# A change to a kernel

A Trainium2 kernel in raw Bass. Each change is traced through the code before it is run; then its result is given, and at the end why.

## The inputs

From the reference program:

~~~python
D_MODEL = 1024
BATCH = 1
SEQ = 512
DEPTH = 2
DEC_BATCH = 8
DEC_SEQ = 1
PAST_LEN = 1024
PAGE_SIZE = 128
ROPE_THETA = 10000.0
LN_EPS = 1e-5
NEG_INF = -1e30
ALPHA = (2 * DEPTH) ** 0.25
BETA = (8 * DEPTH) ** -0.25
N_EVEN = (DEPTH + 1) // 2
N_ODD = DEPTH // 2
WINDOW = 128
SWA_HEADS = 8
SWA_KV_HEADS = 2
SWA_HEAD_DIM = 64
SWA_GROUP = SWA_HEADS // SWA_KV_HEADS
RET_HEADS = 8
RET_DK = 64
RET_DV = 64
RET_CHUNK = 128
SWA_Q_W = SWA_HEADS * SWA_HEAD_DIM
SWA_KV_W = SWA_KV_HEADS * SWA_HEAD_DIM
RET_QK_W = RET_HEADS * RET_DK
RET_V_W = RET_HEADS * RET_DV
EVEN_SPLITS = (SWA_Q_W, SWA_KV_W, SWA_KV_W, RET_QK_W, RET_QK_W, RET_V_W, RET_V_W)
EVEN_IN_W = SWA_Q_W + 2 * SWA_KV_W + 2 * RET_QK_W + 2 * RET_V_W
EVEN_OUT_W = SWA_Q_W + RET_V_W
MLA_HEADS = 8
MLA_Q_RANK = 256
MLA_KV_RANK = 128
MLA_NOPE = 64
MLA_ROPE = 32
MLA_V = 64
MLA_IN_W = MLA_Q_RANK + MLA_KV_RANK + MLA_ROPE
MLA_ROW_W = MLA_KV_RANK + MLA_ROPE
Q_BLOCK = 128
N_MEM = 256
MEM_HEADS = 4
MOE_TOP_K = 2
~~~

The reference program's inputs, by name, type and shape:

~~~text
x_prompt: float32 [1, 512, 1024]
x_sample: float32 [8, 1, 1024]
mem_prompt: float32 [1, 256, 1024]
cache_swa_k: float32 [1, 8, 128, 2, 64]
cache_swa_v: float32 [1, 8, 128, 2, 64]
state_ret: float32 [1, 8, 8, 64, 64]
cache_mla: float32 [1, 80, 128, 160]
page_table: int32 [8, 8]
cache_mem_k: float32 [2, 8, 256, 4, 64]
cache_mem_v: float32 [2, 8, 256, 4, 64]
w_in_even: float32 [1, 1024, 2816]
swa_sink: float32 [1, 8]
ret_gn_g: float32 [1, 512]
ret_gn_b: float32 [1, 512]
w_out_even: float32 [1, 1024, 1024]
w_in_odd: float32 [1, 1024, 416]
mla_q_norm: float32 [1, 256]
mla_kv_norm: float32 [1, 128]
w_uq: float32 [1, 256, 768]
w_uk: float32 [1, 128, 8, 64]
w_uv: float32 [1, 128, 8, 64]
w_out_odd: float32 [1, 512, 1024]
w_mem_q: float32 [2, 1024, 256]
w_mem_k: float32 [2, 1024, 256]
w_mem_v: float32 [2, 1024, 256]
w_mem_o: float32 [2, 256, 1024]
moe_w_group: float32 [2, 1024, 4]
moe_b_group: float32 [2, 4]
moe_w_router: float32 [2, 1024, 16]
moe_b_router: float32 [2, 16]
moe_w_in: float32 [2, 16, 1024, 512]
moe_w_out: float32 [2, 16, 256, 1024]
ln_g: float32 [2, 3, 1024]
ln_b: float32 [2, 3, 1024]
~~~

## The kernel

This version passes the check below. Parts that the changes do not touch are left out, as marked.

~~~python
from contextlib import ExitStack
import numpy as np
import concourse.bass as bass
from concourse import mybir
F32 = mybir.dt.float32
I32 = mybir.dt.int32
U32 = mybir.dt.uint32
ALU = mybir.AluOpType
ACT = mybir.ActivationFunctionType
AX = mybir.AxisListType
P = 128
D = 1024
KD = D // P
SEQ = 512
DB = 8
T = SEQ + DB
# ... lines 17 to 27 left out
SLOTS = 5
ARENA = 20944
PIECE = 2048
EXTRA_SLOTS = 4
LATE_SLOTS = 2
ALL_SLOTS = SLOTS + EXTRA_SLOTS + LATE_SLOTS
GROUP = 32
CAP = 3 * GROUP
SPILL = 2 * T // (CAP + 1)
BLOCKS_M = NE * CAP // P
NB = BLOCKS_M + SPILL
SCATTERED = (BLOCKS_M, BLOCKS_M - 2)
PER_SPILL = ((4, 5), (9, 11))
# ... lines 41 to 47 stand in the diff
    f = np.float32
    pos = np.concatenate([np.arange(SEQ), np.full(DB, PAST)]).astype(f)
    inv64 = (f(10000.0) ** (-np.arange(0, 64, 2, dtype=f) / f(64))).astype(f)
    ang = (pos[None, :] * inv64[:, None]).astype(f)
    cos, sin = np.cos(ang).astype(f), np.sin(ang).astype(f)
    cos_f = np.tile(cos, (4, 1))
    sin_f = np.concatenate([-sin, sin, -sin, sin], 0)
    inv32 = (f(10000.0) ** (-np.arange(0, 32, 2, dtype=f) / f(32))).astype(f)
    ang2 = (pos[:, None] * inv32[None, :]).astype(f)
    c2, s2 = np.cos(ang2).astype(f), np.sin(ang2).astype(f)
    tab = np.zeros((NT * P, 64), f)
    tab[:T] = np.concatenate([c2, c2, -s2, s2], 1)
    rope_t = tab.reshape(NT, P, 64).transpose(1, 0, 2)
    q = np.arange(P)[:, None]
    s = np.arange(2 * P)[None, :]
    band = np.where((q + P - s >= 0) & (q + P - s < P), 0.0, NEG).astype(f)
    h = np.arange(8, dtype=f)
    lg = np.log1p(-np.exp2(f(-5.0) - h)).astype(f)
    by_bank = [0, 2, 4, 6, 1, 3, 5, 7]
    i = np.arange(P, dtype=f)
    diff = i[None, :] - i[:, None]
    decay = np.where(diff[:, None, :] >= 0,
                     np.exp(np.maximum(diff, 0)[:, None, :] * lg[None, :, None]), 0.0) * 0.125
    hp = (2 * np.arange(4)[None, :] + (np.arange(P) // 64)[:, None])
    qdec = np.exp((i[None, None, :] + 1) * lg[hp][:, :, None])
    kdec = np.exp((P - 1 - i)[:, None] * lg[None, :]) * 0.125
    sdec = np.exp(P * lg[hp])
# ... lines 75 to 81 stand in the diff
    token = 4 * np.arange(2)[None, :, None] + np.arange(P)[:, None, None] // 32
    small[:, OWN:OWN + 16] = np.where(token == np.arange(DB)[None, None, :], 0.0, NEG).reshape(P, 16)
    small[:8, 24:32] = vmask
    small[:, 32:36] = iota4
    small[:, 36:44] = -0.5
    small[:, IOTA:IOTA + P] = i
# ... lines 88 to 93 stand in the diff
    route[:, 0] = i[:, None] < i[None, :]
    route[:, 1] = 1.0
    before = np.arange(NE)[None, :] < np.arange(NE)[:, None]
    route[:, 2:4] = before.reshape(1, 2, P)
    return {
        "c_ident": np.eye(P, dtype=f),
        "c_cos": cos_f.astype(f), "c_sin": sin_f.astype(f),
        "c_rope": np.ascontiguousarray(rope_t, f),
        "c_band": band,
        "c_decay": np.ascontiguousarray(decay.astype(f)[:, by_bank]), "c_qdec": qdec.astype(f), "c_small": small,
        "c_route": route, "c_zeros": np.zeros((P, D), f),
# ... lines 105 to 108 left out
def sliding_steps(n):
    out = [("S", 0), ("S", 1), ("W", 0)]
    for i in range(n):
        out += [("T", i)] + ([("S", i + 2)] if i + 2 < n else []) + [("W", i + 1), ("O", i)]
    return out
def latent_steps(n):
    out = [("S", 0), ("S", 1)]
    for i in range(n):
        out += ([("S", i + 2)] if i + 2 < n else []) + [("T", i)] + ([("O", i - 1)] if i else [])
    return out + [("O", n - 1)]
SWA_WEAVE = [[("qr", 1)], [("qr", 2)], [("qr", 3)], [("kr", 0)], [("kr", 1)], [("kr", 2)], [("kr", 3)],
             [("vr", 0)], []]
SWA_SAMPLE = [("kwT",), ("vr", 1), ("swS",), ("g", 0), ("swR",), ("g", 1), ("vgs",), ("swT",), ("swO",)]
# ... lines 122 to 143 stand in the diff
    if name in ("skT", "retG", "sU", "sO", "sOt"):
        return (name, *rest)
    return (*norm_of.get(name, (name, l)), *rest)
PAGE_PE = keys("""pcT.0 pcT.1 pcT.2 pcT.3 pcT.4 pS.0 pcT.5 row.0 pcT.6 pcT.7 pS.1 row.1 pT.0 pTn.0 pT.1 pTn.1 pO.0 pO.1 pOt""")
PAGE_ACT = keys("""pcT.1 pcT.3 pcT.5 pcT.6 exp.0 exp.1 pT.0 pTn.0 pT.1 pTn.1 pO.0 pO.1""")
PAGE_DVE = keys("""pcT.0 pcT.2 pcT.4 max.0 pcT.7 scale.0 max.1 scale.1""")
# ... lines 150 to 203 left out
def decoder_step(nc, io, outs):
# ... lines 205 to 209 left out
    W = []
# ... lines 211 to 219 left out
    for i, last in enumerate(ein_last):
# ... lines 221 to 226 left out
    for l in range(DEPTH):
# ... lines 228 to 246 left out
        for e in range(NE):
            first, last = first_block(e), last_block(e)
# ... lines 249 to 260 left out
    for n, (name, src, shape, last) in enumerate(W):
# ... lines 262 to 266 left out
        before = held.setdefault(slot, [])
# ... lines 268 to 271 left out
    with ExitStack() as ctx:
        def sb(name, shape, dt=F32):
            return ctx.enter_context(nc.sbuf_tensor(name, shape, dt))
# ... lines 275 to 277 left out
        ring = sb("ring", [P, SLOTS, PIECE])
        x = sb("x", [P, NT, D])
        xT = sb("xT", [P, KD, T])
        oT = xT
        ident = sb("ident", [P, P])
        cosf = sb("cosf", [P, T])
        sinf = sb("sinf", [P, T])
        rope_t = sb("rope_t", [P, NT, 64])
# ... lines 286 to 292 stand in the diff
        slot_dest = sb("slot_dest", [P, NB], U32)
        spill = sb("spill", [1, 1 + SPILL], I32)
        lnb = sb("lnb", [P, 2, D])
        mkT = sb("mkT", [P, DEPTH, 2, 256])
        mv = sb("mv", [P, DEPTH, 2, 256])
        wr = sb("wr", [P, DEPTH, KD, 32])
        rb = sb("rb", [P, DEPTH, 20])
        ptab = sb("ptab", [1, 64], I32)
        pbuf = sb("pbuf", [P, 2, 1024])
        pT = sb("pT", [P, 2, 1024])
        rowmax = sb("rowmax", [P, 2, 4])
        negmax = sb("negmax", [P, 2, 4])
        rowsum = sb("rowsum", [P, 2, 4])
        sinke = sb("sinke", [P, 2, 4])
        sinkb = sb("sinkb", [P, 8])
        sinkr = sb("sinkr", [64, 1])
        st = sb("st", [P, 32])
# ... lines 310 to 315 left out
        at = [0]
        def part(*dims, at0=None):
            n = int(np.prod(dims))
            o = at[0] if at0 is None else at0
            if at0 is None:
                at[0] += n
                assert at[0] <= ARENA, at[0]
            v = arena[:, o:o + n]
            names = "abcde"[:len(dims)]
            if len(dims) > 1:
                v = v.rearrange("p (" + " ".join(names) + ") -> p " + " ".join(names),
                                **{c: d for c, d in zip(names, dims)})
            return v
        qaT = part(4, T)
        kaD = part(2, T)
        qrT = part(4, T)
        krT = part(4, T)
        v_tok = part(NT, 640)
        g_s = part(NT, 512)
# ... lines 335 to 343 stand in the diff
        gng = lnb[:, :, 0:512]
        mk = (part(2, 256, at0=4 * T), cosf[:, 0:512].rearrange("p (a b) -> p a b", a=2))
        Kw = part(8, P)
        Vw = part(8, P)
        early_ln = part(2, D, at0=at[0] - 16 * P)
        early_ln_end = at[0]
        ka_tok = part(P)
        ks_tok = part(512)
# ... lines 352 to 354 left out
        soT = part(4, 8)
        o_swa = (lnb[:, :, 512:1024], part(2, 512))
        o_swa_s = part(4, 8)
        qas = soT
        Ss = pT[:, :, :].rearrange("p a (b c) -> p (a b c)", b=2).rearrange("p (b j e) -> p b j e", b=8, j=4)
        mem_tok = pbuf
        memF = (part(KD, 256, at0=0), pT[:, :, :].rearrange("p a (k q) -> p (a k) q", q=256))
        at[0] = 0
# ... lines 363 to 371 left out
        at[0] = 0
# ... lines 373 to 392 left out
        ex = part(2, 256)
# ... lines 394 to 407 left out
        at[0] = 0
# ... lines 409 to 433 left out
        krp = part(16, P, at0=qn_at)
        srow = [part(1032, at0=0), part(1032, at0=qr_at - 512)]
        pTn = part(2, P, at0=1032)
        ctx_row = part(2, P, at0=1288)
        qr_rep = part(8, P, at0=768)
        pTp = pT[:, :, :].rearrange("p a (g r) -> p a g r", g=NPAGE)
# ... lines 440 to 446 stand in the diff
                 "x_out", "x_stored", "half_hidden", "q_wide_zero", "q_wide_ready", "states_out", "tokens_ready", "sq_done", "qrS_zero", "oin_ready", "qrtok_ready"]
        s = {n: sem(n) for n in names}
        pair_full = [sem(f"pair_full{i}") for i in range(4)]
# ... lines 450 to 460 left out
        def pair(key):
            return PS[:, J[key] % 4, :]
        def full(eng, key):
            n = J[key]
            eng.wait_ge(pair_full[n % 4], n // 4 + 1)
        def free(ins, key):
            ins.then_inc(pair_free[J[key] % 4], 1)
# ... lines 468 to 475 left out
        def wview(name):
# ... lines 477 to 481 left out
            elif slot < SLOTS + EXTRA_SLOTS:
                at_ = ARENA - (SLOTS + EXTRA_SLOTS - slot) * PIECE
                v = arena[:, at_:at_ + size]
            else:
                at_ = (slot - SLOTS - EXTRA_SLOTS) * PIECE
# ... lines 487 to 522 left out
        def _(sp):
# ... lines 524 to 529 left out
            def released(n):
                last = W[n][3]
                if last[0] == "moeH half":
                    sp.wait_ge(s["half_hidden"], BLOCKS_M * last[1] + last[2] + 1)
                else:
                    full(sp, last)
            def load_piece(n):
                name, src, shape, last = W[n]
# ... lines 538 to 542 left out
                elif slot >= SLOTS:
# ... lines 544 to 548 left out
                    sp.wait_ge(s["states_out"], 16 * 2 * (DB + 1))
# ... lines 550 to 576 left out
            def memory_cache(l):
# ... lines 578 to 580 left out
                else:
                    full(sp, ("sO",))
                    sp.wait_ge(s["stores_out"], 1)
                    for par in range(2):
                        for b in range(DB):
                            sp.dma_start(ret_s[0, b].rearrange("(j t) k e -> t k j e", t=2)[par],
                                         Ss[par * 64:par * 64 + 64, b, :, :]).then_inc(s["states_out"], 16)
# ... lines 588 to 591 left out
                if l == 0:
                    sp.wait_ge(s["gated_ready"], 5)
# ... lines 594 to 615 left out
        def _(pool):
# ... lines 617 to 626 left out
            def power(v):
                n_rstd[0] += 1
                pool.wait_ge(s["var_ready"], n_rstd[0])
                pool.tensor_tensor(v, v, small[0:v.shape[0], 36:36 + v.shape[1]], ALU.pow).then_inc(s["rstd_ready"], 1)
            def gains(i, t):
                if t == 0:
                    pool.wait_ge(s["ln_in"], 32 * (i + 1))
                    if i % 3 == 1:
                        pool.wait_ge(s["x_out"], 16 * NT * (i // 3 + 1))
                        pool.tensor_scalar(lnb[:, :, :], lnb[:, :, :], ALPHA, None, ALU.mult).then_inc(s["pool_step"], 1)
                        step[0] += 1
                        pool.wait_ge(s["pool_step"], step[0])
                full(pool, ("xT", i, t))
                r = ROWS[t]
                pool.tensor_tensor(x[0:r, t, :], x[0:r, t, :], lnb[0:r, 0, :], ALU.mult).then_inc(s["pool_step"], 1)
                step[0] += 1
                pool.wait_ge(s["pool_step"], step[0])
# ... lines 644 to 748 left out
            for par in range(2):
                for b in range(DB):
                    load(Ss[par * 64:par * 64 + 64, b, :, :],
                         io["state_ret"][0, b].rearrange("(j t) k e -> t k j e", t=2)[par], "state_in")
            pool.wait_ge(s["rope_done"], 14)
            pool.wait_ge(s["const_in"], 16 * 5)
            for n in range(1, 4):
                if n > 1:
                    full(pool, ("retO", n - 1))
                pool.tensor_tensor(qd, qrT[:, :, tile_cols(n)], qdec[:, :, :], ALU.mult).then_inc(s["qd_ready"], 1)
                power(st[:, 16:24])
            power(st[:, 16:24])
            pool.wait_ge(s["qd_ready"], 3)
            load(route[:, :, :], io["c_route"], "route_in")
            pool.wait_ge(s["stored"], 16 * n_stored[0])
# ... lines 764 to 771 stand in the diff
            steps = {"vm": masked_values, "g": lambda n: power(st[0:8, 16:24]), "st": tile_power, "sm": tile_power}
            for key in MEM_POOL:
                steps[key[0]](*key[1:])
                if key == ("vm", 3):
                    pool.wait_ge(s["stored"], 16 * n_stored[0])
                    pool.nop().then_inc(s["stores_out"], 1)
            for l in range(DEPTH):
                if l == 1:
# ... lines 780 to 784 left out
                    for b in range(SP_REQUESTS, DB):
# ... lines 786 to 803 left out
        def _(pe):
            def open_(key):
                n = J[key]
                if n >= 4:
                    pe.wait_ge(pair_free[n % 4], n // 4)
                return PS[:, n % 4, :]
            def close(mm, key):
                mm.then_inc(pair_full[J[key] % 4], 1)
# ... lines 812 to 820 left out
            def quarter(q):
                return {"tile_position": (0, 96)} if q == 3 else {}
# ... lines 823 to 855 left out
            def attention(kind, score, apply, order, between=None):
                steps = {**attention_steps(kind, score, apply), "W": between}
# ... lines 858 to 1004 left out
            steps = {"kwT": window_keys, "swS": window_scores, "swR": window_rows,
# ... lines 1006 to 1013 left out
            def ret_gated(n):
# ... lines 1015 to 1017 left out
                pe.wait_ge(s["gated_ready"], n + 1)
# ... lines 1019 to 1021 left out
            for n in range(4):
# ... lines 1023 to 1044 left out
                if n:
                    taken(pe, ("retU", n - 1))
                    pe.wait_ge(s["qd_ready"], n)
# ... lines 1048 to 1053 left out
                key = ("retU", n)
                o = open_(key)
                taken(pe, ("retK", n))
                for c in range(4):
                    mm = pe.matmul(o[:, c * P:c * P + P], kd[:, c * P:c * P + P], v_tok[:, n, 128 + c * P:256 + c * P],
# ... lines 1059 to 1061 left out
                    memory_steps[step[0]](*step[1:])
                if n:
                    ret_gated(n - 1)
            def sample_keys():
# ... lines 1066 to 1098 stand in the diff
                    return qmT[:, k, tile_cols(t)]
                if i or k >= 4:
                    return oT[:, k, tile_cols(t)]
                return o_swa[k // 2][:, k % 2, tile_cols(t)] if t < 4 else o_swa_s[:, k, :]
            def out_proj(i, t, pieces, last):
                taken(pe, last)
                key = ("y", i, t)
                o = open_(key)
                if t == NT - 1:
                    for n, name in enumerate(pieces):
                        landed(pe, name)
                        w = wview(name)
                        for k in range(2):
                            for q in range(4):
                                mm = pe.matmul(o[32 * q:32 * q + 8, 0:256], out_part(i, 2 * n + k, t), w[:, k, 256 * q:256 * q + 256],
                                               start=(n == 0 and k == 0), stop=(n == len(pieces) - 1 and k == 1), **quarter(q))
                    close(mm, key)
                    return
                for h in range(2):
                    for n, name in enumerate(pieces):
                        landed(pe, name)
                        w = wview(name)
                        for k in range(2):
                            mm = pe.matmul(o[0:ROWS[t], 512 * h:512 * h + 512], out_part(i, 2 * n + k, t),
# ... lines 1123 to 1129 stand in the diff
                    out_proj(3 * l, t, pieces, ("uv", 3) if l else ("retG", t))
                def queries(t):
                    key = ("mq", l, t)
                    o = open_(key)
                    taken(pe, ("xT", 3 * l, t))
                    landed(pe, ("mq", l))
                    w = wview(("mq", l))
# ... lines 1137 to 1156 left out
                def cache_keys(g):
                    key = ("kcT", l, g)
                    o = open_(key)
                    pe.wait_ge(s["kc_in"], 16 * DB * (l + 1))
# ... lines 1161 to 1191 left out
                def sample_outputs():
# ... lines 1193 to 1195 left out
                    pe.wait_ge(s["vc_in"], 16 * DB * (l + 1))
# ... lines 1197 to 1223 left out
                steps = {**retention_tail, "y": project, "x": lambda t: transpose_x(3 * l, t), "mq": queries,
                         **attention_steps(f"mem{l}", score, apply), "kc": cache_keys, "ms": lambda: sample_scores(0),
# ... lines 1226 to 1229 left out
            def experts(l):
# ... lines 1231 to 1305 left out
                steps = {"X": step_x, "H": step_h, "T": step_t, "Y": step_y}
# ... lines 1307 to 1367 left out
            def latent_attention():
# ... lines 1369 to 1393 left out
                steps = {"xT": transpose_x, "oin": oin, "oinT": oin_back, "ukT": latent_keys}
# ... lines 1395 to 1446 left out
                                       start=False, stop=True, **({"tile_position": (b, 0)} if b == 96 else {}))
# ... lines 1448 to 1462 left out
                wide = lambda r0: {"tile_position": (0, 96)} if r0 == 96 else {}
# ... lines 1464 to 1524 left out
                steps = {"pcT": page_latents, "pS": lambda i: open_(("pS", i)), "row": page_scores, "pT": page_probs,
# ... lines 1526 to 1561 left out
        def _(act):
            def copy(dst, src):
                return act.activation(dst, src, ACT.Copy)
            def take(key, dst, src):
                full(act, key)
                free(copy(dst, src(pair(key)) if callable(src) else src), key)
# ... lines 1568 to 1617 left out
            def take_projected(key):
# ... lines 1619 to 1625 left out
                elif key[0] == "g":
                    full(act, key)
                    g, o = gate_views(*key)
                    act.activation(g, o, ACT.Exp, scale=-1.0).then_inc(s["g_exp"], 1)
                else:
# ... lines 1631 to 1633 left out
                    for i in range(2):
                        g, o = gate_views("vgs", i)
                        act.activation(g, o, ACT.Exp, scale=-1.0).then_inc(s["g_exp"], 1)
# ... lines 1637 to 1697 left out
            def row_exps(dst, count, w, scale, sink):
# ... lines 1699 to 1702 left out
                act.activation(dst[0:count, 0:w], dst[0:count, 0:w], ACT.Exp, bias=st[0:count, 26:27], scale=scale,
                               accum_out=st[0:count, 28:29]).then_inc(s["row_exp"], 1)
# ... lines 1705 to 1708 left out
            for key in SWA_SAMPLE:
# ... lines 1710 to 1716 left out
                elif key == ("swT",):
                    row_exps(sRs, 64, P, 0.125, True)
                    take(key, pTs_sw, lambda o: o[:, 0:64])
                elif key == ("swO",):
                    take(key, o_swa_s, lambda o: o[:, 0:32].rearrange("p (c b) -> p c b", c=4))
            def take_gated(n):
                r = ROWS[n]
                take(("retG", n), oT[:, 4:8, tile_cols(n)], lambda o: o[:, 0:4 * r].rearrange("p (c q) -> p c q", c=4))
            for n in range(4):
                for at_ in ("K", "U"):
                    for key in RET_WEAVE.get((at_, n), []):
                        take_memory(key)
                if n:
# ... lines 1730 to 1738 stand in the diff
                    if l == 0 and t == 0:
                        act.wait_ge(s["states_out"], 16 * 2 * (DB + 1))
                    probs_turned(t)
                def queries(t):
                    r = ROWS[t]
                    take(("mq", l, t), qmT[:, :, tile_cols(t)], lambda o: o[:, 0:2 * r].rearrange("p (c q) -> p c q", c=2))
                def wide_queries():
                    taken(act, ("mq", l, 4))
                    act.wait_ge(s["q_wide_zero"], l + 1)
                    for h in range(4):
                        q = 64 * (h % 2)
                        ins = copy(q_wide[q:q + 64, h // 2, :, h], qmT[q:q + 64, h // 2, 512:520])
                    ins.then_inc(s["q_wide_ready"], 1)
                def row_exps():
                    key = ("msS", l)
                    n_rows[0] += 1
                    act.wait_ge(s["row_neg"], n_rows[0])
                    for i in range(2):
# ... lines 1757 to 1763 stand in the diff
                         "rex": row_exps,
                         "mT": lambda: take(("msT", l), pTm, lambda o: o[:, 0:512].rearrange("p (i c r) -> p i c r", i=2, c=2)),
                         "mO": lambda: take(("msO", l), qmT[:, :, 512:520], lambda o: o[:, 0:16].rearrange("p (c b) -> p c b", c=2)),
                         "lc": lambda t: take(("lg", l, t), logitT[:, tile_cols(t)], lambda o: o[:, 0:ROWS[t]])}
                for key in MEM_ACT[l]:
                    steps[key[0]](*key[1:])
            def experts(l):
# ... lines 1771 to 1791 left out
                def step_h(b):
# ... lines 1793 to 1796 left out
                    act.activation(ex[:, b % 2, :], pair(key)[:, 0:256], ACT.Exp, scale=-1.0).then_inc(s["moe_exp"], 1)
# ... lines 1798 to 1804 left out
                steps = {"X": step_x, "H": step_h, "T": lambda b: None, "Y": step_y}
# ... lines 1806 to 1810 left out
                with spilled(act, l):
# ... lines 1812 to 1815 left out
                    for j in range(SPILL):
# ... lines 1817 to 1819 left out
                        act.activation(ex[:, 0, :], PS[:, 1, 0:256], ACT.Exp, scale=-1.0).then_inc(sem_["act"], 1)
# ... lines 1821 to 1823 left out
                        act.activation(rows_at, PS[:, 2, :], ACT.Copy, scale=slot_gate[:, BLOCKS_M + j:BLOCKS_M + j + 1]).then_inc(sem_["act"], 1)
            def latent_attention():
# ... lines 1826 to 1849 left out
                steps = {"xT": turned, "oin": latent_squares, "oinT": back,
# ... lines 1851 to 1860 left out
                    take(("qrT", t), qrT2[:, :, tile_cols(t)], lambda o: o[:, 0:256].rearrange("p (c q) -> p c q", c=2))
# ... lines 1862 to 1885 left out
                steps = {"pcT": page_latents, "exp": page_exps,
# ... lines 1887 to 1909 left out
            for t in range(NT):
# ... lines 1911 to 1913 left out
                act.activation(rstd[0:r, t, 0:1], squares[0:r, t % 3:t % 3 + 1], ACT.Sqrt, scale=1.0 / D,
                               bias=small[0:r, EPSILON:EPSILON + 1]).then_inc(s["root_ready"], 1)
# ... lines 1916 to 1921 left out
        def _(dve):
            steps = [0]
            def link(ins):
                ins.then_inc(s["vec_step"], 1)
                steps[0] += 1
                dve.wait_ge(s["vec_step"], steps[0])
# ... lines 1928 to 1936 left out
            def gate(what, i):
                g, o = gate_views(what, i)
                dve.wait_ge(s["g_exp"], GATES.index((what, i)) + 1)
                link(dve.tensor_scalar(g, g, 1.0, None, ALU.add))
                link(dve.reciprocal(g, g))
                ins = dve.tensor_tensor(g, o, g, ALU.mult)
# ... lines 1943 to 1952 left out
            def attention_steps(kind):
# ... lines 1954 to 1975 left out
                def scale(i):
# ... lines 1977 to 1988 left out
            def sliding_attention(between):
                maxima, scale = attention_steps("swa")
# ... lines 1991 to 2001 left out
            def latent_blocks(between):
                maxima, scale = attention_steps("mla")
# ... lines 2004 to 2026 left out
            def memory_row_maxima(l):
# ... lines 2028 to 2030 left out
                dve.tensor_scalar(st[:, 26:28], st[:, 24:26], -SCALE["mem0"], None, ALU.mult).then_inc(s["row_neg"], 1)
# ... lines 2032 to 2057 left out
            def new_state(n):
# ... lines 2059 to 2067 left out
                dve.tensor_tensor(S[0:64, :, :], u[0:64, :, 0:64], S[0:64, :, :], ALU.add)
                free(dve.tensor_tensor(S[64:P, :, :], u[64:P, :, 64:P], S[64:P, :, :], ALU.add), key)
            def head_views(n):
                r = ROWS[n]
                flat = o_t[0:r, n % 2, :]
                return flat, flat.rearrange("p (h e) -> p h e", h=8), st[0:r, 8:16], st[0:r, 16:24]
            def centred(n):
                key = ("retO", n) if n < 4 else ("sOt",)
                r = ROWS[n]
                full(dve, key)
                if n >= 2:
                    full(dve, ("retG", n - 2))
                flat, heads, mean, var = head_views(n)
                by_bank = flat.rearrange("p (c q e) -> p q c e", c=4, q=2)
# ... lines 2082 to 2088 stand in the diff
                free(dve.tensor_tensor(by_bank, o, mean_b.unsqueeze(3).to_broadcast([r, 2, 4, 64]), ALU.subtract), key)
            def gated(n):
                r = ROWS[n]
                flat, heads, mean, var = head_views(n)
                sqr = o_u[0:r, :].rearrange("p (h e) -> p h e", h=8)
                wide = lambda a: a.unsqueeze(2).to_broadcast([r, 8, 64])
                taken(dve, ("retO", n) if n < 4 else ("sOt",))
# ... lines 2096 to 2101 left out
                dve.tensor_tensor(flat, flat, g_s[0:r, n, :], ALU.mult).then_inc(s["gated_ready"], 1)
# ... lines 2103 to 2114 left out
            def new_sample_state(j):
                key = ("sU", j)
                full(dve, key)
                u = pair(key).rearrange("p (b e) -> p b e", b=DB)
                for q in (0, 64):
# ... lines 2120 to 2125 stand in the diff
                o = pair(key)
                m = rms[0:r, t % 2, :]
                tab = rope_t[0:r, t, :]
                kr = rows[0:r, t, P:ROW_W]
# ... lines 2130 to 2137 left out
                free(dve.tensor_tensor(tm[:, 16:32], o[0:r, 384:400], tab[:, 48:64], ALU.mult), key)
                taken(dve, key)
                link(dve.tensor_tensor(kr, kr, tm, ALU.add))
                dve.tensor_copy(kr4[0:r, t % 2, :].rearrange("p (a b) -> p a b", a=4),
                                kr.unsqueeze(1).to_broadcast([r, 4, 32])).then_inc(s["oin_ready"], 1)
            def residual(i, t):
# ... lines 2144 to 2151 left out
                if t == NT - 1:
                    for q in range(4):
                        xq = xt[:, 256 * q:256 * q + 256]
                        ins = dve.scalar_tensor_tensor(xq, xq, ALPHA, pair(key)[32 * q:32 * q + 8, 0:256], ALU.mult, ALU.add)
# ... lines 2156 to 2166 left out
            def normalise(t, n):
                r = ROWS[t]
                dve.wait_ge(s["rstd_ready"], n)
                dve.tensor_scalar(x[0:r, t, :], x[0:r, t, :], mv_t[0:r, t, 0:1], rstd[0:r, t, 0:1], ALU.subtract, ALU.mult).then_inc(normed[t], 1)
# ... lines 2171 to 2178 left out
            def memory_stage(l):
                maxima, scale = attention_steps(f"mem{l}")
                n_of = {}
                def sample_gated(n):
                    centred(n)
                    gated(n)
                def tile_stats(i, t):
                    residual(i, t)
                    n_of[t] = stats(x[:, t, :], t)
                def gains(t):
                    xt = x[0:ROWS[t], t, :]
                    full(dve, ("xT", 3 * l, t))
                    dve.wait_ge(normed[t], 3 * l + 1)
                    dve.wait_ge(s["ln_in"], 32 * (3 * l + 1))
# ... lines 2193 to 2199 stand in the diff
                         "xm": lambda t: to_xT(3 * l + 1, t)}
                for key in MEM_DVE[l]:
                    steps[key[0]](*key[1:])
# ... lines 2203 to 2215 left out
            def combine_latents(after):
                n_of = {}
# ... lines 2218 to 2221 left out
                def finished(t):
                    r = ROWS[t]
                    dve.wait_ge(s["rstd_ready"], n_of[t])
                    dve.tensor_scalar(x[0:r, t, :], x[0:r, t, :], centre[0:r, t % 3:t % 3 + 1], rstd[0:r, t, 0:1], ALU.add, ALU.mult
                                      ).then_inc(normed[t], 1)
                steps = {"a": lambda t: first_add(2, t), "b": lambda t: second_add(2, t), "s": spread, "n": finished,
# ... lines 2228 to 2230 left out
            def combine_last():
                def rooted(t):
                    r = ROWS[t]
                    xt = x[0:r, t, :]
                    scale, mid = rstd[0:r, t, 0:1], centre[0:r, t % 3:t % 3 + 1]
# ... lines 2236 to 2240 left out
                    dve.scalar_tensor_tensor(xt, xt, scale, lnb[0:r, 1, :], ALU.mult, ALU.add).then_inc(s["last_ready"], 1)
                def summed(t):
# ... lines 2243 to 2251 left out
                    else:
                        for q in range(4):
                            xq = xt[:, 256 * q:256 * q + 256]
                            ins = dve.scalar_tensor_tensor(xq, pair(key)[32 * q:32 * q + r, 0:256], 1.0, xq, ALU.mult, ALU.add,
# ... lines 2256 to 2273 left out
            def router(l):
# ... lines 2275 to 2362 left out
                for c in range(2):
                    ins = dve.tensor_tensor(hot_block[:, NT * c:NT * c + NT, 0, :], hot4[:, c], numbers.unsqueeze(2).to_broadcast([P, NT, NB]),
# ... lines 2365 to 2386 left out
            def experts(l):
# ... lines 2388 to 2424 left out
                with spilled(dve, l):
# ... lines 2426 to 2431 left out
                    for j in range(SPILL):
                        dve.wait_ge(sem_["act"], 3 * j + 2)
                        gated_units(PS[:, 1, :], ex[:, 0, :], gate_up[:, 0, :], link_spilled).then_inc(sem_["dve"], 1)
# ... lines 2435 to 2448 left out
            def latent_attention():
                dve.memset(qlS, 0.0)
                dve.memset(qrS, 0.0).then_inc(s["qrS_zero"], 1)
                def rotate(t):
# ... lines 2453 to 2467 left out
                    else:
                        link(dve.tensor_tensor(q, q, u, ALU.add))
                        dve.tensor_copy(qr_rep[0:8, :, :].rearrange("p h (a e) -> p h a e", a=4),
                                        q.unsqueeze(2).to_broadcast([8, 8, 4, 32])).then_inc(s["qrtok_ready"], 1)
                def take(key, dst, src):
                    full(dve, key)
                    free(dve.tensor_copy(dst, src), key)
# ... lines 2475 to 2481 left out
                def gains(i):
                    if i == GAIN_BLOCKS:
                        dve.wait_ge(s["ln_in"], 32 * 3)
                    if i >= GAIN_BLOCKS:
                        t, c = divmod(i - GAIN_BLOCKS, 2)
                        xt = x[0:ROWS[t], t, :]
                        ins = dve.tensor_tensor(xt, xt, lnb[0:ROWS[t], c, :], (ALU.mult, ALU.add)[c])
# ... lines 2489 to 2495 left out
                for i in range(2):
                    own = small[:, OWN + 8 * i:OWN + 8 * i + 8]
                    ins = dve.tensor_tensor(srow[i][:, 1024:1032], pair(key)[:, 512 * i:512 * i + 8], own, ALU.add)
                free(ins, key)
                taken(dve, key)
                def page_maxima(i):
# ... lines 2502 to 2506 left out
                    dve.tensor_scalar(st[:, 26:27], st[:, 24:25], -SCALE["mla"], None, ALU.mult).then_inc(s["row_neg"], 1)
                def page_scale(i):
# ... lines 2509 to 2511 left out
                    dve.tensor_scalar(srow[i], srow[i], st[:, 30:31], None, ALU.mult).then_inc(s["row_probs"], 1)
# ... lines 2513 to 2569 left out
~~~

## The check

Each version is built for the chip and then run in the instruction-level simulator with its race detector on. The run must end, and the outputs must be finite and agree with the reference within bounds. A version can fail by a data race, a semaphore race, a deadlock, NaN or inf, wrong values, a read of memory that it has not written, or a refusal by the build. The simulator fills memory that was never written with NaN and refuses most reads of bytes that still belong to an earlier tile.

## Change 1, to the kernel above

~~~diff
--- before.py
+++ after.py
@@ -41,7 +41,7 @@
 SHARE = 4
 NOWHERE = 2048
 STEPS = (T - 1) // CAP
-LIMITS, TOKENS, FILLED, EPSILON, IOTA, OWN, SELECT = 44, 52, 57, 58, 60, 192, 208
+LIMITS, TOKENS, FILLED, EPSILON, IOTA, OWN, SELECT, HEAD_CHUNK, SAMPLE_OF = 44, 52, 57, 58, 60, 192, 208, 228, 232
 def tile_cols(t):
     return slice(t * P, t * P + ROWS[t])
 def shape_constants():
@@ -75,7 +75,7 @@
     sdec1 = np.exp(lg[hp])
     vmask = np.eye(8)
     iota4 = np.tile(np.arange(4) - 8.0, (P, 1))
-    small = np.zeros((P, 228), f)
+    small = np.zeros((P, 264), f)
     small[:, 0:8] = kdec
     small[:, 8:12] = sdec
     small[:, 12:16] = sdec1
@@ -88,6 +88,11 @@
     small[:, LIMITS:LIMITS + STEPS] = CAP * np.arange(1, STEPS + 1)
     small[:DB, FILLED] = 1.0
     small[:, EPSILON] = EPS
+    row, head = np.arange(P) // 32, np.arange(P) % 32
+    small[:, HEAD_CHUNK:HEAD_CHUNK + 4] = (head[:, None] // 2 == np.arange(4)[None, :])
+    for n in range(4):
+        own = (4 * (n // 2) + row[:, None] == np.arange(8)[None, :]) & (head[:, None] % 2 == n % 2) & (head[:, None] < 8)
+        small[:, SAMPLE_OF + 8 * n:SAMPLE_OF + 8 * n + 8] = own
     small[:, SELECT:SELECT + 20] = np.arange(P)[:, None] % 32 == np.arange(20)[None, :]
     small[:, TOKENS:TOKENS + NT] = i[:, None] + P * np.arange(NT)[None, :]
     route = np.zeros((P, 4, P), f)
@@ -122,22 +127,22 @@
 RET_WEAVE = {("K", 0): [("memF", 0, 0), ("memF", 0, 1)], ("K", 1): [("mkv", 0, 0)], ("K", 2): [("mkv", 0, 1)], ("K", 3): [("mkT", 0)]}
 def keys(text):
     return [tuple(int(w) if w.isdigit() else w for w in word.split(".")) for word in text.split()]
-MEM_PE = [keys("""y.0 skT y.1 sU.0 sU.1 sU.2 y.2 sU.3 retG.3 x.0 x.1 sO x.2 sOt y.3 retG.4 mq.0 mq.1 S.0 x.3 mq.2 S.1 T.0 S.2
+MEM_PE = [keys("""y.0 skT y.1 sU.0 sU.1 y.2 sU.2 sU.3 retG.3 x.0 x.1 sO x.2 sOt y.3 retG.4 mq.0 mq.1 S.0 x.3 mq.2 S.1 T.0 S.2
                   mq.3 O.0 T.1 S.3 T.2 y.4 kc.0 O.1 T.3 kc.1 O.2 mo.0 x.4 mo.1 mq.4 mo.2 ms kc.2 kc.3 O.3 ms2 mo.3 mT xm.0 mO
                   xm.1 mo.4 xm.2 lg.0 lg.1 xm.3 xm.4 lg.2 lg.3 lg.4 rt"""),
           keys("""y.0 y.1 x.0 y.2 x.1 y.3 x.2 y.4 mq.0 mq.1 x.3 S.0 S.1 mq.2 mq.3 T.0 S.2 O.0 T.1 mo.0 T.2 x.4 O.1 O.2 mq.4 S.3
                   mo.1 mo.2 kc.0 kc.1 T.3 O.3 ms kc.2 kc.3 ms2 mo.3 mT xm.0 xm.1 xm.2 mO mo.4 xm.3 lg.0 lg.1 lg.2 xm.4 lg.3 lg.4
                   rt""")]
-MEM_DVE = [keys("""st.0 n.0 st.1 su.0 su.1 n.1 su.2 st.2 su.3 xa.0 n.2 xa.1 ga.1 xa.2 qz g.4 ga.2 ga.0 st.3 n.3 mx.0 ga.3 sc.0
+MEM_DVE = [keys("""st.0 n.0 st.1 su.0 su.1 n.1 su.2 st.2 su.3 xa.0 n.2 xa.1 so ga.1 xa.2 qz g.4 ga.2 ga.0 st.3 n.3 mx.0 ga.3 sc.0
                    xa.3 mx.1 mx.2 sc.1 sc.2 mx.3 sc.3 st.4 n.4 xa.4 sm.0 sm.1 sm.2 nm.0 nm.2 rm ga.4 nm.1 rsc sm.3 xm.0 nm.3 xm.1
                    sm.4 xm.2 nm.4 xm.3 xm.4"""),
            keys("""qz st.0 n.0 st.1 xa.0 n.1 ga.0 st.2 xa.1 n.2 ga.1 st.3 st.4 n.3 xa.2 n.4 ga.2 xa.3 mx.0 mx.1 ga.3 sc.0 sc.1
                    mx.2 sc.2 sm.0 xa.4 ga.4 nm.0 mx.3 sm.1 sc.3 sm.2 nm.1 nm.2 rm rsc sm.3 xm.1 nm.3 xm.0 xm.2 sm.4 xm.3 nm.4 xm.4""")]
-MEM_ACT = [keys("""kst tg.3 xa.0 xa.1 so xa.2 tg.4 qm.0 qm.1 ex.0 qm.2 xa.3 tc.0 ex.1 ex.2 qm.3 oc.0 tc.1 ex.3 tc.2 kc.0 oc.1 tc.3
+MEM_ACT = [keys("""kst qs tg.3 xa.0 xa.1 xa.2 tg.4 qm.0 qm.1 ex.0 qm.2 xa.3 tc.0 ex.1 ex.2 qm.3 oc.0 tc.1 ex.3 tc.2 kc.0 oc.1 tc.3
                    kc.1 oc.2 xa.4 qm.4 qw kc.2 kc.3 oc.3 rex mT xm.0 mO xm.1 lc.0 lc.1 xm.2 xm.3 xm.4 lc.2 lc.3 lc.4"""),
            keys("""xa.0 xa.1 qm.0 xa.2 qm.1 xa.3 ex.0 ex.1 qm.2 qm.3 tc.0 oc.0 ex.2 tc.1 tc.2 xa.4 oc.1 oc.2 qm.4 qw ex.3 kc.0
                    kc.1 tc.3 kc.2 kc.3 oc.3 rex mT xm.1 xm.0 mO xm.2 lc.0 lc.1 xm.3 lc.2 xm.4 lc.3 lc.4""")]
-MEM_POOL = keys("""vm.0 vm.1 st.0 vm.2 st.1 vm.3 st.2 g.4 st.3 st.4 sm.0 sm.1 sm.2 sm.3 sm.4""")
+MEM_POOL = keys("""vm.0 vm.1 vm.2 vm.3 st.0 st.1 st.2 g.4 st.3 st.4 sm.0 sm.1 sm.2 sm.3 sm.4""")
 def memory_job(l, name, *rest):
     norm_of = {"y": ("y", 3 * l), "x": ("xT", 3 * l), "mo": ("y", 3 * l + 1), "xm": ("xT", 3 * l + 1), "kc": ("kcT", l), "ms": ("msS", l),
                "S": ("memS", l), "T": ("memT", l), "O": ("memO", l), "mT": ("msT", l), "mO": ("msO", l)}
@@ -286,7 +291,7 @@
         band = sb("band", [P, 256])
         decay = sb("decay", [P, 8, P])
         qdec = sb("qdec", [P, 4, P])
-        small = sb("small", [P, 228])
+        small = sb("small", [P, 264])
         lnc = sb("lnc", [P, 3 * DEPTH, 2, KD])
         route = qdec
         block_tokens = sb("block_tokens", [P, NB], U32)
@@ -335,9 +340,11 @@
         swap0 = at[0]
         swapb = part(2, T)
         retP = part(8, P, at0=swap0)
-        vmk = [part(8, P, at0=swap0), part(8, P, at0=at[0])]
+        vmk = part(8, P, at0=swap0)
         kd = part(512)
         qd = part(4, P)
+        q_state = qd.rearrange("p a b -> p (a b)")[:, 0:DB * GROUP].rearrange("p (b n) -> p b n", b=DB)
+        o_state = kd.rearrange("p (i c e) -> p i c e", i=2, c=4)
         S = part(4, 64)
         o_t = part(2, 512)
         o_u = part(512)
@@ -440,7 +447,7 @@
         names = ["mem_loaded", "const_in", "ident_in", "router_in", "sink_in", "gn_in", "cache_in",
                  "state_in", "newk_in", "kc_in", "vc_in", "odd_in", "ptab_in", "pages_in", "late_pages_in", "ln_in", "stored",
                  "var_ready", "rstd_ready", "x_ready", "last_ready", "swapped", "rope_done", "negmax_ready", "probs_ready",
-                 "vec_step", "pool_step", "g_exp", "qd_ready", "vm_ready", "gated_ready",
+                 "vec_step", "pool_step", "g_exp", "qd_ready", "vm_ready", "q_state_zero", "q_state_ready", "gated_ready",
                  "row_neg", "row_exp", "row_probs", "router_neg", "router_exp", "moe_exp",
                  "moe_done", "picks_ready", "places_ready", "route_in", "rope_in", "sum_ready", "squares_ready", "lnc_in", "cleared", "held_ready", "root_ready",
                  "wr_zero", "stores_out", "rows_out",
@@ -764,8 +771,11 @@
             load_ln(0, early_ln)
             memory_out(0)
             def masked_values(j):
-                full(pool, ("sU", j - 2) if j >= 2 else ("retU", 3))
-                pool.tensor_tensor(vmk[j % 2][0:8, :, :], v_tok[0:8, 4, 128 + j * P:256 + j * P].unsqueeze(1).to_broadcast([8, 8, P]),
+                if j == 0:
+                    full(pool, ("retO", 3))
+                    full(pool, ("retU", 3))
+                    pool.memset(q_state, 0.0).then_inc(s["q_state_zero"], 1)
+                pool.tensor_tensor(vmk[32 * j:32 * j + 8, :, :], v_tok[0:8, 4, 128 + j * P:256 + j * P].unsqueeze(1).to_broadcast([8, 8, P]),
                                    small[0:8, 24:32].unsqueeze(2).to_broadcast([8, 8, P]), ALU.mult).then_inc(s["vm_ready"], 1)
             def tile_power(t):
                 power(rstd[0:ROWS[t], t, 0:1])
@@ -1066,33 +1076,40 @@
                 key = ("skT",)
                 o = open_(key)
                 for c in range(4):
-                    mm = pe.transpose(o[0:8, c * P:c * P + P], krT[:, c, 512:520], ident[:, :])
+                    mm = pe.matmul(o[32 * c:32 * c + 8, 0:P], krT[:, c, 512:520], ident[:, :], start=True, stop=True, **quarter(c))
                 close(mm, key)
-            def state_update(j):
-                key = ("sU", j)
-                o = open_(key)
+            def state_updates(j):
+                if j % 2 == 0:
+                    return
+                pairs = [(i, open_(("sU", i))) for i in (j - 1, j)]
                 taken(pe, ("skT",))
                 pe.wait_ge(s["vm_ready"], j + 1)
                 for h in range(2):
-                    mm = pe.matmul(o[:, 512 * h:512 * h + 512], ks_tok[0:8, j * P:j * P + P],
-                                   vmk[j % 2][0:8, 4 * h:4 * h + 4, :], start=True, stop=True)
-                close(mm, key)
+                    last = []
+                    for i, o in pairs:
+                        rows_ = slice(32 * i, 32 * i + 8)
+                        last.append(pe.matmul(o[:, 512 * h:512 * h + 512], ks_tok[rows_, 0:P], vmk[rows_, 4 * h:4 * h + 4, :], start=True, stop=True,
+                                              **({"tile_position": (96, 0)} if i == 3 else {})))
+                for (i, o), mm in zip(pairs, last):
+                    close(mm, ("sU", i))
             def state_output():
                 key = ("sO",)
                 o = open_(key)
                 taken(pe, ("sU", 3))
-                for b in range(DB):
-                    for h in range(8):
-                        q, c = 64 * (h % 2), h // 2
-                        mm = pe.matmul(o[q:q + 64, c * 8 + b:c * 8 + b + 1], Ss[q:q + 64, b, c, :],
-                                       qrT[q:q + 64, c, 512 + b:513 + b], start=True, stop=True)
+                pe.wait_ge(s["q_state_ready"], 1)
+                for i in range(2):
+                    for q in range(4):
+                        mm = pe.matmul(o[32 * q:32 * q + 32, 512 * i:512 * i + 256], q_state[:, 4 * i + q, :], Ss[:, 4 * i + q, :, :],
+                                       start=True, stop=True, **quarter(q))
                 close(mm, key)
             def state_output_back():
                 key = ("sOt",)
                 o = open_(key)
                 taken(pe, ("sO",))
-                for c in range(4):
-                    mm = pe.transpose(o[0:8, c * P:c * P + P], soT[:, c, :], ident[:, :])
+                for par in range(2):
+                    for i in range(2):
+                        at_ = SAMPLE_OF + 8 * (2 * i + par)
+                        mm = pe.matmul(o[0:8, 256 * par:256 * par + 256], small[:, at_:at_ + 8], o_state[:, i, :, :], start=(i == 0), stop=(i == 1))
                 close(mm, key)
             def out_part(i, k, t):
                 if i % 3 == 1:
@@ -1123,7 +1140,7 @@
                                            w[:, k, 512 * h:512 * h + 512], start=(n == 0 and k == 0),
                                            stop=(n == len(pieces) - 1 and k == 1))
                 close(mm, key)
-            retention_tail = {"skT": sample_keys, "retG": ret_gated, "sU": state_update, "sO": state_output, "sOt": state_output_back}
+            retention_tail = {"skT": sample_keys, "retG": ret_gated, "sU": state_updates, "sO": state_output, "sOt": state_output_back}
             def memory_stage(l):
                 pieces = [("out", l, i) for i in range(2 if l else 4)]
                 def project(t):
@@ -1730,9 +1747,15 @@
                     take_gated(n - 1)
             def sample_keys():
                 full(act, ("skT",))
-                free(act.activation(ks_tok[0:8, :], pair(("skT",))[0:8, 0:512], ACT.Copy, scale=0.125), ("skT",))
-            def state_outputs():
-                take(("sO",), soT, lambda o: o[:, 0:32].rearrange("p (c b) -> p c b", c=4))
+                for c in range(4):
+                    ins = act.activation(ks_tok[32 * c:32 * c + 8, 0:P], pair(("skT",))[32 * c:32 * c + 8, 0:P], ACT.Copy, scale=0.125)
+                free(ins, ("skT",))
+            def state_queries():
+                act.wait_ge(s["q_state_zero"], 1)
+                for par in range(2):
+                    rows_ = slice(64 * par, 64 * par + 64)
+                    ins = copy(q_state[rows_, :, par:8:2], qrT[rows_, :, 512:520].rearrange("p c b -> p b c"))
+                ins.then_inc(s["q_state_ready"], 1)
             def memory_stage(l):
                 exps, probs_turned, outputs = attention_steps(f"mem{l}")
                 def turned(t):
@@ -1757,7 +1780,7 @@
                         ins = act.activation(sRm[:, i, :], pair(key)[:, 512 * i:512 * i + 256], ACT.Exp, bias=st[:, 26 + i:27 + i],
                                              scale=0.125, accum_out=st[:, 28 + i:29 + i])
                     free(ins, key)
-                steps = {"kst": sample_keys, "tg": take_gated, "so": state_outputs,
+                steps = {"kst": sample_keys, "tg": take_gated, "qs": state_queries,
                          "xa": lambda t: take_xT(3 * l, range(t, t + 1)), "xm": lambda t: take_xT(3 * l + 1, range(t, t + 1)),
                          "qm": queries, "ex": exps, "tc": turned, "oc": outputs, "qw": wide_queries,
                          "kc": lambda g: take(("kcT", l, g), KcT[:, g % 2, :, :, :], lambda o: o.rearrange("p (a b c) -> p a b c", a=2, b=2)),
@@ -2082,7 +2105,7 @@
                 if n < 4:
                     o = pair(key)[0:r, :].rearrange("p (q n) -> p q n", q=2)[:, :, 0:256].rearrange("p q (c e) -> p q c e", c=4)
                 else:
-                    o = pair(key)[0:r, 0:512].rearrange("p (c q e) -> p q c e", c=4, q=2)
+                    o = pair(key)[0:r, 0:512].rearrange("p (q c e) -> p q c e", c=4, q=2)
                 mean_b = mean.rearrange("p (c q) -> p q c", q=2)
                 link(dve.tensor_reduce(mean_b, o, AX.X, ALU.add))
                 link(dve.tensor_scalar(mean, mean, 1.0 / 64, None, ALU.mult))
@@ -2120,6 +2143,11 @@
                     ins = dve.scalar_tensor_tensor(Ss[q:q + 64, :, j, :], Ss[q:q + 64, :, j, :], small[q:q + 64, 12 + j:13 + j],
                                                    u[q:q + 64, :, q:q + 64], ALU.mult, ALU.add)
                 free(ins, key)
+            def own_chunks():
+                key = ("sO",)
+                full(dve, key)
+                free(dve.tensor_tensor(o_state, pair(key).rearrange("p (i n) -> p i n", i=2)[:, :, 0:256].rearrange("p i (c e) -> p i c e", c=4),
+                                       small[:, HEAD_CHUNK:HEAD_CHUNK + 4].unsqueeze(1).unsqueeze(3).to_broadcast([P, 2, 4, 64]), ALU.mult), key)
             def latent_rows(t):
                 key = ("oin", t)
                 r = ROWS[t]
@@ -2193,7 +2221,7 @@
                     rows_of = lnb if l else early_ln
                     link(dve.tensor_tensor(xt, xt, rows_of[0:ROWS[t], 0, :], ALU.mult))
                     link(dve.tensor_tensor(xt, xt, rows_of[0:ROWS[t], 1, :], ALU.add))
-                steps = {"su": new_sample_state, "g": sample_gated, "st": lambda t: tile_stats(3 * l, t), "n": lambda t: normalise(t, n_of[t]),
+                steps = {"su": new_sample_state, "so": own_chunks, "g": sample_gated, "st": lambda t: tile_stats(3 * l, t), "n": lambda t: normalise(t, n_of[t]),
                          "xa": lambda t: to_xT(3 * l, t), "mx": maxima, "sc": scale, "qz": lambda: wide_queries(l),
                          "rm": lambda: memory_row_maxima(l), "rsc": lambda: memory_row_scale(l),
                          "ga": gains, "sm": lambda t: tile_stats(3 * l + 1, t), "nm": lambda t: normalise(t, n_of[t]),
~~~

### Trace

1. The hunks in order.
- Constants: `HEAD_CHUNK`=228, `SAMPLE_OF`=232; `small` grows to 264 columns on the host and in SBUF; two new mask tables.
- `MEM_PE[0]`: `y.2` moves before `sU.2`. `MEM_DVE[0]` gains `so`. `MEM_ACT[0]` loses `so` and gains `qs`. `MEM_POOL` runs `vm.0` to `vm.3` first.
- Arena: `vmk` becomes one view at `swap0`; `q_state` aliases `qd[0:256]`; `o_state` aliases `kd`.
- Semaphores `q_state_zero`, `q_state_ready` are added.
- Pool `masked_values`: waits only at j=0, clears `q_state`, writes `vmk[32j:32j+8]`.
- PE: `skT` is four column-tiled matmuls; `sU` runs in row-tiled twos; `sO` is 8 matmuls; `sOt` is 4 accumulating matmuls.
- ACT: `sample_keys` copies four quadrants; `state_queries` replaces `state_outputs`.
- DVE: `centred(4)` reads layout `(q c e)`; new `own_chunks` frees `sO`.

2. Tables. `SELECT` ends at 228, `HEAD_CHUNK` covers 228 to 232, `SAMPLE_OF` covers 232 to 264, which equals the new width. The host array and the SBUF tensor agree.

3. Operand legality in `masked_values`. The output starts at partition 32j = 0, 32, 64, 96, while both inputs, `v_tok[0:8, ...]` and `small[0:8, 24:32]`, start at partition 0. Can GpSimd write to other partitions than it reads? The Trainium skill, "GPSIMD Engine Reference", says core k owns partitions 16k to 16k+15 for ordinary compute, and that for `tensor_tensor` each core works on its native 16. It states no build refusal for differing start partitions. The back-end check it describes elsewhere compares the start partitions of inputs, which match here (0 and 0). The passing code shifts partitions on DVE (`pair(key)[32 * q:32 * q + 8, 0:256]` into `xq`), which proves nothing for Pool. The question stays open, a possible refusal or wrong value that the printed lines do not decide.

4. Who last uses the bytes of `vmk` and `q_state`? `vmk` spans 1024 elements at `swap0`, the bytes of `retP` (swapb is 2·520 = 1040, so it fits and no longer overlaps `kd`). `q_state` is `qd`, written by Pool for n=1..3 and read by PE under `qd_ready`. At j=0 Pool waits `full(pool, ("retO", 3))` and `full(pool, ("retU", 3))`. Pool's own loop uses `full(pool, ("retO", n - 1))` before rewriting `qd`, so `retO` full is the release of `qd`; `retO.3` releases the last version. Pool's last write of `qd` is complete through `pool.wait_ge(s["qd_ready"], 3)`. The four `vmk` writes hit disjoint partitions 0-7, 32-39, 64-71, 96-103, so dropping the `sU, j-2` waits leaves no overwrite. The readers of `retP` are in lines left out.

5. `q_state` chain. Memset increments `q_state_zero` to 1; ACT waits for 1, writes columns 0,2,4,6 on partitions 0-63 and 1,3,5,7 on partitions 64-127, then increments `q_state_ready` on the second copy; the ACT queue is strict FIFO. PE waits for 1 in `state_output`. Shapes: `[64, 8, 4]` out and `[64, b=8, c=4]` in. All 256 elements were first set by the memset, so the unwritten columns read 0.

6. `skT`. Matmul c has `krT[:, c, 512:520]` as [128, 8] and `ident` as [128, 128], giving [8, 128] at partitions 32c, columns 0:128, one bank, different quadrants. Each `start=True` clears its own quadrant only. `quarter(3)` gives tile (0, 96), matching the output start. ACT copies exactly these four blocks to `ks_tok[32c:32c+8, 0:128]`, input and output on equal partitions, and frees on the last.

7. `sU` in twos. At j=1 it opens `sU.0` and `sU.1`, waits `vm_ready` ≥ 2; at j=3 it opens `sU.2`, `sU.3`, waits ≥ 4. The increments come from four Pool instructions in order. `ks_tok[rows_]` and `vmk[rows_]` start at the same partition 32i, and i=3 names tile (96, 0). Do two row tiles share a bank? The Trainium skill, "PSUM — Partial Sum Buffer", forbids that at the same time. With `y.0` at index a: skT a+1, y.1 a+2, sU.0 a+3, sU.1 a+4, y.2 a+5, sU.2 a+6, sU.3 a+7. The two open pairs are adjacent slots, hence four different banks. After h=1, `last` holds each pair's final matmul, and the h=0 matmuls precede them in PE order.

8. Deadlock over pairs? `sU.0` needs the free of job a−1, `retG.2`, given by ACT `take_gated(2)`; `sU.1` needs the free of `y.0`, given by DVE `st.0`. `y.2` needs `skT` freed by ACT `kst`. `sU.2` needs `y.1` freed by `st.1`; `sU.3` needs `sU.0` freed by `su.0`, now before `sU.2` is closed. DVE order is `st.0 n.0 st.1 su.0 su.1 n.1 su.2 st.2 su.3`: `su.0` needs only `sU.0` full, which precedes. `n.0` needs Pool `st.0`, which follows `vm.0` to `vm.3`, and those wait only on `retO.3` and `retU.3`. This is why all `vm` could move first. `retG.3` (a+8) needs `sU.1` freed by `su.1`; x.0 (a+9) needs `y.2` freed by `st.2`; x.1 needs `su.2`; `sO` (a+11) needs `su.3`. x.2 (a+12) needs `tg.3`; `sOt` (a+13) needs x.0 taken and `so`, which DVE reaches after `xa.1`, before `xa.2`. No cycle forms. The stores wait after `("vm", 3)` now comes earlier on Pool and depends on DMAs Pool already issued.

9. `sO` values. For b = 4i+q, output row 32q+h, column (c,e) is the sum over partitions of `q_state[p,b,h]·Ss[p,b,c,e]`. Column h=2c'+par holds chunk c' on half par, so c=h//2 is head h's output. `HEAD_CHUNK` keeps c == head//2, and gives 0 for heads 8 to 31. `taken(pe, ("sU", 3))` orders the reads after the DVE updates of `Ss`, freed last by `su.3`. Written PSUM: all 128 partitions, columns 0:256 and 512:768, exactly what `own_chunks` reads.

10. `o_state` over `kd`. `kd` was read by `retU.3` matmuls, earlier in PE order than `sO`, and DVE waits `full(dve, ("sO",))`; matmuls complete in order. The first `vmk` view that used to cover `kd` is gone. PE reads `o_state` after `taken(pe, ("sO",))`, the free carried by the writing instruction itself.

11. `sOt`. n = 2i+par: the mask selects rows with 4i+row == b, head parity par, head < 8. The sum over rows leaves, for each c, head 2c+par. Groups: par=0 start and stop at columns 0:256, then par=1 at 256:512, same bank and quadrant. The second start clears bits after the first group has ended, and the data stays. Layout is (par, c, e), matching `(q c e)` in `centred`. `soT` has no printed reader left.

12. Weighing. Semaphore counts, pair order and arithmetic close on printed lines, and so do the aliases, except that the readers of `retP` are in lines left out. The riskiest new access is the Pool write to `vmk[32 * j:32 * j + 8]`: its ordering is closed by `pe.wait_ge(s["vm_ready"], j + 1)` and the two waits at j=0, while its partition shift is the one open point, which would show as a refusal at build. Next comes the memset over `qd`, closed by `full(pool, ("retO", 3))`. No fault is certain, so a pass is the likelier result, with refusal as the main alternative.

Verdict before the run: it passes the check (chance of passing: 62 in 100).

### Result

The version failed with a data race.

~~~text
RaceCondition: Serialization hazard (Pool instruction with Q7 core 2 writing SBUF partitions 32-47 then Pool instruction with Q7 core 0 writing SBUF partitions 32-47): the earlier instruction is Pool instruction #90 and engine Pool is only synchronized with Pool instructions through #81 when the current instruction issues; two Q7 cores both reading, or both writing, the same 16 SBUF partitions at the same time can corrupt data and hang the Pool engine (seen on trn2 hardware). Make the Pool engine wait for the earlier instruction's completion before it issues the current one.
Earlier instruction:
I-1912 :  PL Memset wait:S[pair_full1]>=20 out=[dt.float32@arena_set+14592:[[20944, 128], [1, 256]]] mode=Const constant=0  update:S[q_state_zero]++1
Current instruction:
I-1914 :  PL TensorTensor out=[dt.float32@arena_set+683248:[[20944, 8], [1, 1024]]] in=[dt.float32@arena_set+10096:[[20944, 8], [0, 8], [1, 128]], dt.float32@small_set+24:[[264, 8], [1, 8], [0, 128]]] op=AluOpType.mult  update:S[vm_ready]++1
~~~

## Trying a fix

The message pairs the `q_state` memset (I-1912, Pool #90) with `masked_values(1)` (I-1914). The memset covers 128 partitions, so core 2 writes 32-47. I-1914 starts at 683248 = 32·20944 + 13040, hence `vmk` partition 32. Cores count from the operand's start, so core 0 writes there. Pool is synchronised only through #81. The change's output slice `vmk[32 * j:32 * j + 8, :, :]` behind an unawaited memset set this off. The same slip stands at the other end: after `vm.1` to `vm.3`, `tile_power` writes `rstd` from partition 0, giving cores 2, 4 and 6 the groups core 0 just wrote. A repair needs Pool waits for `q_state_zero` after the memset and `vm_ready` 4 after `vm.3`. The quadrant layout serves the row tiles and stays.

~~~diff
--- before.py
+++ after.py
@@ -776,4 +776,5 @@
                     full(pool, ("retU", 3))
                     pool.memset(q_state, 0.0).then_inc(s["q_state_zero"], 1)
+                    pool.wait_ge(s["q_state_zero"], 1)
                 pool.tensor_tensor(vmk[32 * j:32 * j + 8, :, :], v_tok[0:8, 4, 128 + j * P:256 + j * P].unsqueeze(1).to_broadcast([8, 8, P]),
                                    small[0:8, 24:32].unsqueeze(2).to_broadcast([8, 8, P]), ALU.mult).then_inc(s["vm_ready"], 1)
@@ -784,4 +785,5 @@
                 steps[key[0]](*key[1:])
                 if key == ("vm", 3):
+                    pool.wait_ge(s["vm_ready"], 4)
                     pool.wait_ge(s["stored"], 16 * n_stored[0])
                     pool.nop().then_inc(s["stores_out"], 1)
~~~

The first wait puts the memset, and the Pool compute before it, ahead of every shifted write. The four `vm` instructions use only core 0, so they need no wait among themselves. The second wait closes them before `st.0`. Both counts are reached by Pool instructions already issued, so no cycle is added. The remaining risk is a fault that the early stop hid, such as a left-out load over the reused arena bytes or a value error; a pass remains likelier. Chance of passing: 77 in 100.

The patched version passed the check.

The pass confirms that the two Pool waits together clear the message; the patched version was not run on a chip. It cures the fault, since both waits are real completions. The first also holds `vm.0`, whose write from partition 0 belongs to core 0 as in the memset, so that overlap is given up; the wait could stand before `vm.1`. No run tested the wait for `vm_ready` alone, so its need is argued, not proven.

## Why change 1 failed

The rule comes from the message: two Q7 cores that both write, or both read, the same 16 partitions at once are a hazard, even on different bytes. The Trainium skill, "GPSIMD Engine Reference", says consecutive Pool instructions are no barrier between cores.

Before the change there was no memset here, and `vmk[j % 2][0:8, :, :]` kept each write on its inputs' own partitions. The message reports corruption and hangs on trn2 hardware, so a chip is at risk too.

The trace in hindsight. Step 3 saw the shifted Pool output but asked only about legality: "a possible refusal or wrong value". It never asked which core does the write or what runs beside it. The fixed map it worked from, core k on partitions 16k to 16k+15, is false for an operand that starts on another partition. The shift itself caused no refusal in the patched version.

Step 4 compared the `vmk` writes only with each other, "disjoint partitions 0-7, 32-39, 64-71, 96-103", and step 5 followed the memset only to ACT. No step set the memset beside the Pool instructions printed directly below it with no `pool.wait_ge`, or the last `vm` writes beside the `power` that follows.

Step 12 calls the ordering of the `vmk` writes closed. Its `pe.wait_ge(s["vm_ready"], j + 1)` orders PE, not Pool, and its two waits at j=0 stand before the memset, so neither orders the memset before `vm.1`. For the same reason its `full(pool, ("retO", 3))` closes the memset only against earlier uses of `qd`, and the partition shift was not "the one open point".

The pair indices of steps 7 and 8 recount correctly: retG.3 a+8, x.0 a+9, x.1 a+10, `sO` a+11, x.2 a+12, `sOt` a+13. Step 10 misnames the `vmk` view that covered `kd`: it was the second, the old `part(8, P, at0=at[0])` after `swapb`, while the first lay at `swap0` below `kd`. Its conclusion stands, since that view is gone.

To carry over. When a change adds, moves or alters a Pool compute instruction, count the cores of each operand from that operand's start partition. Then list the Pool compute instructions before and after it that touch the same groups of 16 partitions. Where two different cores would both write, or both read, one group, the Pool engine must have waited for the earlier instruction's completion before it issues the later one, even where the bytes differ. Where the same core serves the group in both, this hazard asks for no wait.
